# A change to a kernel

A Trainium2 kernel in Tile. Each change is traced through the code before it is run; then its result is given, and at the end why.

## The inputs

From the reference program:

~~~python
D_MODEL = 1024
BATCH = 1
SEQ = 2048
DEPTH = 1
CHUNK = 64
N_META = 16
D_MIX = D_MODEL
HEAD_DIM = 64
LRU_WIDTH = D_MIX // 4
LRU_HEADS = LRU_WIDTH // HEAD_DIM
CONV_A = 4
LRU_C = 8.0
FOX_WIDTH = D_MIX // 2
FOX_HEADS = FOX_WIDTH // HEAD_DIM
Q_BLOCK = 128
RWKV_WIDTH = D_MIX - LRU_WIDTH - FOX_WIDTH
RWKV_HEADS = RWKV_WIDTH // HEAD_DIM
W_RANK = 64
A_RANK = 64
G_RANK = 128
V_RANK = 32
GN_EPS = 64e-5
A_COLS = 2 * LRU_WIDTH
B_COLS = 3 * FOX_WIDTH + FOX_HEADS
C_COLS = 3 * RWKV_WIDTH + W_RANK + A_RANK + G_RANK
D_IN = A_COLS + B_COLS + C_COLS
C_SPLITS = (RWKV_WIDTH, 2 * RWKV_WIDTH, 3 * RWKV_WIDTH, 3 * RWKV_WIDTH + W_RANK, 3 * RWKV_WIDTH + W_RANK + A_RANK)
D_FF = 2816
CONV_F = 3
EPS = 1e-6
kernel_name = "hybrid_lru_fox_rwkv7_stream_block"
~~~

The reference program's inputs, by name, type and shape:

~~~text
x: float32 [1, 2048, 1024]
meta_tokens: float32 [16, 1024]
norm_mix_pre: float32 [1, 1024]
norm_mix_post: float32 [1, 1024]
norm_ffn_pre: float32 [1, 1024]
norm_ffn_post: float32 [1, 1024]
w_in: float32 [1, 1024, 3080]
w_out: float32 [1, 1024, 1024]
lru_conv_w: float32 [1, 4, 256]
lru_conv_b: float32 [1, 256]
lru_gate_a_w: float32 [1, 4, 64, 64]
lru_gate_a_b: float32 [1, 256]
lru_gate_x_w: float32 [1, 4, 64, 64]
lru_gate_x_b: float32 [1, 256]
lru_lambda: float32 [1, 256]
fox_f_bias: float32 [1, 8]
rwkv_mu: float32 [1, 1024]
rwkv_w0: float32 [1, 256]
rwkv_w_up: float32 [1, 64, 256]
rwkv_a0: float32 [1, 256]
rwkv_a_up: float32 [1, 64, 256]
rwkv_g_up: float32 [1, 128, 256]
rwkv_v0: float32 [0, 256]
rwkv_v_down: float32 [0, 256, 32]
rwkv_v_up: float32 [0, 32, 256]
rwkv_k_k: float32 [1, 256]
rwkv_k_a: float32 [1, 256]
rwkv_r_k: float32 [1, 4, 64]
rwkv_ln_w: float32 [1, 256]
rwkv_ln_b: float32 [1, 256]
ffn_up: float32 [1, 1024, 5632]
ffn_conv: float32 [1, 3, 5632]
ffn_down: float32 [1, 2816, 1024]
~~~

## The kernel

This version passes the check below. Parts that the changes do not touch are left out, as marked.

~~~python
from contextlib import ExitStack
import concourse.bass as bass
import concourse.tile as tile
from concourse import mybir
from concourse.masks import make_identity
from concourse._compat import with_exitstack
F32 = mybir.dt.float32
F32R = mybir.dt.float32r
BF16 = mybir.dt.bfloat16
I32 = mybir.dt.int32
AF = mybir.ActivationFunctionType
ALU = mybir.AluOpType
AX = mybir.AxisListType
PSUM = bass.MemoryType.PSUM
DRAM = bass.MemoryType.DRAM
P = 128
D = 1024
KD = D // P
META = 16
SEQ = 2048
T = SEQ + META
EPS = 1e-6
PAD = 64
A_ROWS = 512
C_ROWS = 1024
FF = 2816
NFF = FF // P
class Core:
    def __init__(self, tc, ctx):
        self.tc = tc
        self.nc = tc.nc
        self.ctx = ctx
        self.uid = 0
        nc = self.nc
        self.const = ctx.enter_context(tc.tile_pool(name="const", bufs=1))
        self.ident = self.const.tile([P, P], F32, name="ident")
        make_identity(nc, self.ident[:])
        self.flip = 0
    def n(self, s):
        self.uid += 1
        return f"{s}_{self.uid}"
    def evac(self, out, src):
        self.flip ^= 1
        if self.flip:
            self.nc.scalar.activation(out, src, AF.Copy)
        else:
            self.nc.vector.tensor_copy(out, src)
    def row_bcast(self, vec, name):
        n = vec.shape[0]
        t = self.const.tile([P, n], F32, name=name)
        self.nc.sync.dma_start(t[:], vec.rearrange("(o n) -> o n", o=1).broadcast_to([P, n]))
        return t
RSQRT_SEED = float(0x5F3759DF)
def rsqrt(nc, y, x, t):
    stt = nc.vector.scalar_tensor_tensor
    nc.vector.tensor_scalar(y.bitcast(I32), x.bitcast(I32), -0.5, RSQRT_SEED, op0=ALU.mult, op1=ALU.add)
    for _ in range(3):
        stt(t, y, -0.5, y, op0=ALU.mult, op1=ALU.mult)
        nc.vector.tensor_tensor(t, t, x, op=ALU.mult)
        stt(y, t, 1.5, y, op0=ALU.add, op1=ALU.mult)
def rstd_from(nc, v, ss, width):
    stt = nc.vector.scalar_tensor_tensor
    ms, hx, y, t = (v[:, i : i + 1] for i in range(4))
    nc.vector.tensor_scalar(ms, ss, 1.0 / width, EPS, op0=ALU.mult, op1=ALU.add)
    nc.vector.tensor_scalar(hx, ms, -0.5, None, op0=ALU.mult)
    nc.vector.tensor_scalar(y.bitcast(I32), ms.bitcast(I32), -0.5, RSQRT_SEED, op0=ALU.mult, op1=ALU.add)
    for _ in range(3):
        stt(t, y, hx, y, op0=ALU.mult, op1=ALU.mult)
        stt(y, t, 1.5, y, op0=ALU.add, op1=ALU.mult)
    return y
def rstd_of(core, pool, src, rows, width, junk):
    v = pool.tile([P, 6], F32, tag="rs", name=core.n("rs"))
    ss = v[:rows, 4:5]
    core.nc.scalar.activation(junk, src, AF.Square, accum_out=ss)
    return rstd_from(core.nc, v[:rows], ss, width)
def norm_transpose(core, pool, psum, src, rows, gain, pieces):
    nc = core.nc
    xt = pool.tile([P, D], F32, tag="nt_x", name=core.n("xt"))
    nc.sync.dma_start(xt[:rows], src)
    junk = pool.tile([P, D], BF16, tag="nt_j", name=core.n("xj"), bufs=1)
    rs = rstd_of(core, pool, xt[:rows], rows, D, junk[:rows])
    nc.vector.scalar_tensor_tensor(xt[:rows], xt[:rows], rs, gain[:rows], op0=ALU.mult, op1=ALU.mult)
    for k0 in range(0, KD, 4):
        ps = psum.tile([P, 4, P], F32, tag="mm", name=core.n("pst"))
# ... lines 85 to 93 left out
def split(core, pool, raw, tag, shape, bufs=None):
    nc = core.nc
    kw = {} if bufs is None else {"bufs": bufs}
    hi = pool.tile(shape, F32R, tag=tag + "h", name=core.n(tag + "h"), **kw)
    lo = pool.tile(shape, F32R, tag=tag + "l", name=core.n(tag + "l"), **kw)
    nc.scalar.activation(hi[:], raw, AF.Copy)
    nc.vector.tensor_tensor(lo[:], raw, hi[:], op=ALU.subtract)
    return hi, lo
def mm3(nc, out, ah, al, bh, bl, first, last):
    nc.tensor.matmul(out, ah, bh, start=first, stop=False)
    nc.tensor.matmul(out, ah, bl, start=False, stop=False)
    nc.tensor.matmul(out, al, bh, start=False, stop=last)
def w_in_tokens(part):
    tiles = [(0, META)] + [(META + P * i, P) for i in range(SEQ // P)]
    cuts = ((0, 4, 6), (6, 9, 11), (11, 14, 17))[part]
    return [tiles[a:e] for a, e in zip(cuts, cuts[1:])]
def w_in_norm(core, pools, psum, x, meta, gain, part):
    blocks = []
    for b, tl in enumerate(w_in_tokens(part)):
        t0 = tl[0][0]
        n = sum(r for _, r in tl)
        hi = pools["xn"].tile([P, KD, n], F32R, tag=f"xh{b}", name=core.n("xh"))
        lo = pools["xn"].tile([P, KD, n], F32R, tag=f"xl{b}", name=core.n("xl"))
        blocks.append((t0, n, tl, hi, lo))
    for t0, n, tl, hi, lo in blocks:
        for s, rows in tl:
            src = meta if s < META else x[s - META : s - META + rows, :]
            norm_transpose(core, pools["nt"], psum, src, rows, gain, [(hi, lo, s - t0, 0, rows)])
    return blocks
def w_in_weights(core, pools, w_in, c0):
    raw = pools["w"].tile([P, KD, P], F32, tag="wraw", name=core.n("wraw"), bufs=1)
    core.nc.sync.dma_start(raw[:], w_in[:, c0 : c0 + P].rearrange("(k p) c -> p k c", p=P))
    return split(core, pools["w"], raw[:], "w", [P, KD, P])
def w_in_step(core, pools, psum, weights, block, kind, c0, scr):
    nc = core.nc
    wh, wl = weights
    st = pools["st"]
    t0, n, tl, hi, lo = block
    ps = psum.tile([P, 512], F32, tag="mm", name=core.n("psp"))
    for k in range(KD):
        mm3(nc, ps[:, :n], wh[:, k], wl[:, k], hi[:, k], lo[:, k], k == 0, k == KD - 1)
    if kind in ("q", "k"):
        sc = 0.125 if kind == "q" else 1.0
        r0 = c0 - (512 if kind == "q" else 1024)
        oh = st.tile([P, 400], F32R, tag="sth", name=core.n("sth"))
        ol = st.tile([P, 400], F32R, tag="stl", name=core.n("stl"))
        nc.scalar.activation(oh[:, :n], ps[:, :n], AF.Copy, scale=sc)
        nc.vector.scalar_tensor_tensor(ol[:, :n], ps[:, :n], sc, oh[:, :n], op0=ALU.mult, op1=ALU.subtract)
        nc.sync.dma_start(scr[kind + "h"][r0 : r0 + P, t0 : t0 + n], oh[:, :n].bitcast(F32))
        nc.sync.dma_start(scr[kind + "l"][r0 : r0 + P, t0 : t0 + n], ol[:, :n].bitcast(F32))
        return
    o = st.tile([P, 400], F32, tag="sth", name=core.n("stp"))
    core.evac(o[:, :n], ps[:, :n])
    if kind == "v":
        r0 = c0 - 1536
        pt = psum.tile([P, 4, P], F32, tag="mm", name=core.n("psv"))
        for i, (s, rows) in enumerate(tl):
            nc.tensor.transpose(pt[:rows, i], o[:, s - t0 : s - t0 + rows], core.ident[:])
        ot = st.tile([P, 4, P], F32, tag="stv", name=core.n("stv"), bufs=1)
        i0 = 0
        if tl[0][1] < P:
# ... lines 155 to 157 left out
            i0 = 1
        m = len(tl)
        core.evac(ot[:, i0:m], pt[:, i0:m])
        s = tl[i0][0]
# ... lines 162 to 164 left out
    else:
        r0 = c0 if kind == "a" else c0 - 2056 + A_ROWS
        nc.sync.dma_start(scr["p"][r0 : r0 + P, PAD + t0 : PAD + t0 + n], o[:, :n])
def w_in_gate(core, pools, psum, w_in, blocks, scr):
    nc = core.nc
    c0 = 2048
    raw = pools["w"].tile([P, KD, 8], F32, tag="fraw", name=core.n("fraw"), bufs=1)
    nc.sync.dma_start(raw[:], w_in[:, c0 : c0 + 8].rearrange("(k p) c -> p k c", p=P))
    w = pools["w"].tile([P, KD, P], F32R, tag="wh", name=core.n("fw"))
# ... lines 174 to 176 left out
    for t0, n, tl, hi, lo in blocks:
        ps = psum.tile([P, 512], F32, tag="mm", name=core.n("psf"))
# ... lines 179 to 181 left out
        a = pools["st"].tile([8, 400], F32, tag="sth", name=core.n("fa"))
        nc.scalar.activation(a[:, :n], ps[32:40, :n], AF.Copy)
        o = pools["st"].tile([8, 400], F32, tag="stl", name=core.n("fo"))
        nc.vector.tensor_tensor(o[:, :n], ps[0:8, :n], a[:, :n], op=ALU.add)
        nc.sync.dma_start(scr["f"][:, t0 : t0 + n], o[:, :n])
    yield
def w_in_part(core, pools, psum, w_in, blocks, scr):
    yield from w_in_gate(core, pools, psum, w_in, blocks, scr)
    units = [("c", 2056 + P * i) for i in range(8)] + [("a", P * i) for i in range(4)]
    units += [(s, c + P * i) for s, c in (("k", 1024), ("v", 1536), ("q", 512)) for i in range(4)]
    for kind, c0 in units[:-2]:
        w = w_in_weights(core, pools, w_in, c0)
        for block in blocks:
            w_in_step(core, pools, psum, w, block, kind, c0, scr)
        yield
    last = [(w_in_weights(core, pools, w_in, c0), kind, c0) for kind, c0 in units[-2:]]
    for block in blocks:
        for w, kind, c0 in last:
            w_in_step(core, pools, psum, w, block, kind, c0, scr)
        yield
def scratch(tc, ctx, core):
    dr = ctx.enter_context(tc.tile_pool(name="scr", bufs=1, space=DRAM))
    scr = {
        "p": dr.tile([A_ROWS + C_ROWS, PAD + T], F32, name="scr_p"),
        "v": dr.tile([T, 512], F32, name="scr_v"),
        "f": dr.tile([8, T], F32, name="scr_f"),
        "ch": dr.tile([8, T], F32, name="scr_ch"),
        "cl": dr.tile([8, T], F32, name="scr_cl"),
        "den": dr.tile([8, T], F32, name="scr_den"),
        "rden": dr.tile([8, T], F32, name="scr_rden"),
        "mix": dr.tile([D, T], F32, name="scr_mix"),
        "h": dr.tile([T, D], F32, name="scr_h"),
        "ff": dr.tile([FF, SEQ], F32, name="scr_ff"),
    }
    for s in ("qh", "ql", "kh", "kl"):
        scr[s] = dr.tile([512, T], F32, name="scr_" + s)
    return scr
NH = 8
NKT = 17
NEG = -1e30
MAX_CUTS = [0, 400, 912, 1424, 1936, 2064]
def attn_consts(core):
    nc = core.nc
    c = core.const
    core.future = c.tile([P, P], F32, name="future")
    nc.gpsimd.memset(core.future[:], 0.0)
    nc.gpsimd.affine_select(
        out=core.future[:], in_=core.future[:], compare_op=ALU.is_ge, fill=NEG, base=0,
        pattern=[[-1, P]], channel_multiplier=1,
    )
    core.ones_row = c.tile([1, P], F32, name="ones_row")
    nc.vector.memset(core.ones_row[:], 1.0)
    core.ccol = c.tile([P, NKT, NH], F32, name="ccol")
    nc.vector.memset(core.ccol[:], 0.0)
    core.cref = c.tile([P, NKT, NH], F32, name="cref")
    core.csum = c.tile([NH, 1], F32, name="csum")
    nc.vector.memset(core.csum[:], 0.0)
    core.ones_8 = c.tile([NH, 1], F32, name="ones_8")
    nc.vector.memset(core.ones_8[:], 1.0)
def gate_block(core, R, f_bias, scr, tl):
    nc = core.nc
    t0, n = tl[0][0], sum(r for _, r in tl)
    if t0 == 0:
        core.fb = core.const.tile([NH, 1], F32, name="fb")
        nc.sync.dma_start(core.fb[:], f_bias.rearrange("(h o) -> h o", o=1))
    def new(s, dt=F32):
        return R.t([NH, 400], s, dt)[:, :n]
    x = new("k")
    nc.sync.dma_start(x, scr["f"][:, t0 : t0 + n])
    a = new("r")
    nc.scalar.activation(a, x, AF.Abs, bias=core.fb[:])
    nc.scalar.activation(a, a, AF.Exp, scale=-1.0)
    nc.scalar.activation(a, a, AF.Ln, bias=1.0)
    nc.vector.tensor_scalar(x, x, core.fb[:], 0.0, op0=ALU.add, op1=ALU.min)
    nc.vector.tensor_tensor(x, x, a, op=ALU.subtract)
    c = new("sq")
    nc.vector.tensor_tensor_scan(c, core.ones_8[:].to_broadcast([NH, n]), x, core.csum[:], op0=ALU.mult, op1=ALU.add)
    nc.vector.tensor_copy(core.csum[:], c[:, n - 1 : n])
    ch, cl = new("k", F32R), new("r", F32R)
    nc.scalar.activation(ch, c, AF.Copy, scale=-1.0)
    nc.vector.scalar_tensor_tensor(cl, c, -1.0, ch, op0=ALU.mult, op1=ALU.subtract)
    nc.sync.dma_start(scr["ch"][:, t0 : t0 + n], ch.bitcast(F32))
    nc.sync.dma_start(scr["cl"][:, t0 : t0 + n], cl.bitcast(F32))
    j0 = 0 if t0 == 0 else 1 + (t0 - META) // P
    ps = R.pe()
    for i, (s, rows) in enumerate(tl):
        nc.tensor.transpose(ps[:rows, NH * i : NH * i + NH], c[:, s - t0 : s - t0 + rows], core.ident[:NH, :NH])
        nc.vector.tensor_copy(core.ccol[:rows, j0 + i], ps[:rows, NH * i : NH * i + NH])
    ps = R.pe()
    js = slice(j0, j0 + len(tl))
    w = len(tl) * NH
    nc.tensor.matmul(
        ps[:, :w], core.ones_row[:], core.ccol[0:1, js].rearrange("p j h -> p (j h)"), start=True, stop=True
    )
    nc.vector.tensor_copy(core.cref[:, js].rearrange("p j h -> p (j h)"), ps[:, :w])
class Attn:
    def __init__(self, core, pool, psum, scr):
        self.core, self.pool, self.psum, self.scr = core, pool, psum, scr
        nc = self.nc = core.nc
        self.turn = {"q3": 0, "k2": 0, "v1": 0}
        self.ring = {"q3": [], "k2": [], "v1": []}
        for i in range(2):
            q3 = pool.tile([67, 512], F32R, tag=f"q3_{i}", name=core.n("q3"), bufs=1)
            nc.vector.memset(q3[64:67, :].bitcast(F32), 1.0)
            self.ring["q3"].append(q3)
            k2 = pool.tile([67, T], F32R, tag=f"k2_{i}", name=core.n("k2"), bufs=1)
            nc.vector.memset(k2[64:65, :].bitcast(F32), 1.0)
            self.ring["k2"].append(k2)
            v1 = pool.tile([P, NKT, 65], F32, tag=f"v1_{i}", name=core.n("v1"), bufs=1)
            nc.gpsimd.memset(v1[:, :, 64:65], 1.0)
            self.ring["v1"].append(v1)
    def next(self, s):
        self.turn[s] ^= 1
        return self.ring[s][self.turn[s]]
    def t(self, shape, tag, dt=F32):
        return self.pool.tile(shape, dt, tag=tag, name=self.core.n(tag))
    def ps(self, tag, bufs):
        return self.psum.tile([P, 512], F32, tag=tag, name=self.core.n(tag), bufs=bufs)
    def keys(self, h, nt):
        nc, scr = self.nc, self.scr
        n = META + P * (nt - 1)
        r = slice(64 * h, 64 * h + 64)
        k1 = self.t([P, T], "k1", F32R)
        k2, v1 = self.next("k2"), self.next("v1")
        k1f, k2f = k1[:].bitcast(F32), k2[:].bitcast(F32)
        nc.sync.dma_start(k2f[0:64, :n], scr["kh"][r, :n])
        nc.sync.dma_start(k2f[65:66, :n], scr["ch"][h : h + 1, :n])
        nc.sync.dma_start(k2f[66:67, :n], scr["cl"][h : h + 1, :n])
        nc.sync.dma_start(k1f[0:64, :n], scr["kh"][r, :n])
        nc.sync.dma_start(k1f[64:128, :n], scr["kl"][r, :n])
        nc.sync.dma_start(v1[:META, 0, 0:64], scr["v"][0:META, r])
        nc.sync.dma_start(v1[:, 1:nt, 0:64], scr["v"][META:n, r].rearrange("(j p) d -> p j d", p=P))
        return k1, k2, v1
    def maxima(self, h, b, keys):
        nc, core, scr = self.nc, self.core, self.scr
        k1, k2, v1 = keys
        r = slice(64 * h, 64 * h + 64)
        if b < 0:
            t0, n, qt, ref = 0, META, [(0, META, 0)], 0
        else:
            t0, n, ref = META + 512 * b, 512, 4 * b + 1
            qt = [(P * i, P, META + P * (4 * b + i)) for i in range(4)]
        ts = slice(t0, t0 + n)
        q3 = self.next("q3")
        q1 = self.t([P, 512], "q1", F32R)
        q2 = self.t([65, 512], "q2", F32R)
        nc.sync.dma_start(q3[0:64, :n].bitcast(F32), scr["qh"][r, ts])
        nc.sync.dma_start(q1[0:64, :n].bitcast(F32), scr["qh"][r, ts])
        nc.sync.dma_start(q1[64:128, :n].bitcast(F32), scr["qh"][r, ts])
        nc.sync.dma_start(q2[0:64, :n].bitcast(F32), scr["ql"][r, ts])
        nq = len(qt)
        mc = self.t([P, 4, 6], "mc")
        nc.vector.memset(mc[:], NEG)
        for i, (qo, rows, prior) in enumerate(qt):
            for ci in range(len(MAX_CUTS) - 1):
                a, e = MAX_CUTS[ci], min(MAX_CUTS[ci + 1], prior + rows)
                if a >= e:
                    break
                ps = self.ps("mx", 2)
                nc.tensor.matmul(ps[:rows, : e - a], q3[:, qo : qo + rows], k2[:, a:e], start=True, stop=True)
                full = min(e, prior) - a
                if full > 0:
                    nc.vector.tensor_reduce(mc[:rows, i, ci : ci + 1], ps[:rows, :full], axis=AX.X, op=ALU.max)
                if e == prior + rows:
                    junk = self.t([P, P], "mj")
                    nc.vector.tensor_tensor_reduce(
                        junk[:rows, :rows], ps[:rows, full : full + rows], core.future[:rows, :rows],
                        1.0, NEG, ALU.add, ALU.max, mc[:rows, i, 5:6],
                    )
        sh = self.t([P, 4], "sh")
        rows = qt[0][1]
        nc.vector.tensor_reduce(sh[:rows, :nq], mc[:rows, :nq], axis=AX.X, op=ALU.max)
        nc.vector.tensor_scalar(
            sh[:rows, :nq], sh[:rows, :nq], -1.0, core.cref[:rows, ref, h : h + 1], op0=ALU.mult, op1=ALU.subtract
        )
        ps = self.ps("mx", 2)
        nc.tensor.transpose(ps[:nq, :rows], sh[:rows, :nq], core.ident[:rows, :rows])
        shr = self.t([4, P], "shr", F32R)
        nc.scalar.activation(shr[:nq, :rows], ps[:nq, :rows], AF.Copy)
        nc.sync.dma_start(q2[64:65, :n].bitcast(F32), shr[:nq, :rows].bitcast(F32))
        bias = self.t([P, NKT], "bias")
        nc.vector.tensor_scalar(
            bias[:], core.ccol[:, :, h], -1.0, core.cref[:, ref, h : h + 1], op0=ALU.mult, op1=ALU.add
        )
        return q1, q2, bias
    def weights(self, h, b, keys, queries):
        nc, core, scr = self.nc, self.core, self.scr
        k1, k2, v1 = keys
        q1, q2, bias = queries
        if b < 0:
            t0, n = 0, META
            kt = [(0, 0, META, 0, True)]
        else:
            t0, n = META + 512 * b, 512
            kt = [(0, 0, META, 0, False)] + [(j, META + P * (j - 1), P, 0, False) for j in range(1, 4 * b + 1)]
            kt += [(4 * b + 1 + i, META + P * (4 * b + i), P, P * i, True) for i in range(4)]
        ts = slice(t0, t0 + n)
        po = self.psum.tile([65, 512], F32, tag="pv", name=core.n("po"), bufs=1)
        for jj, (j, ks, rows, c0, diag) in enumerate(kt):
            w = n - c0
            ps = self.ps("sc", 2)
            nc.tensor.matmul(ps[:rows, :w], k1[:, ks : ks + rows], q1[:, c0:n], start=True, stop=False)
            nc.tensor.matmul(ps[:rows, :w], k2[0:65, ks : ks + rows], q2[:, c0:n], start=False, stop=True)
            p = self.pool.tile([P, 512], F32, tag="p", name=core.n("p"), bufs=3)
            nc.scalar.activation(p[:rows, :w], ps[:rows, :w], AF.Exp, bias=bias[:rows, j : j + 1])
            if diag:
                nc.gpsimd.affine_select(
                    out=p[:rows, :rows], in_=p[:rows, :rows], compare_op=ALU.is_ge, fill=0.0, base=0,
                    pattern=[[1, rows]], channel_multiplier=-1,
                )
            nc.tensor.matmul(po[:, c0:n], v1[:rows, j], p[:rows, :w], start=jj == 0, stop=jj == len(kt) - 1)
        o = self.t([65, 512], "o")
        core.evac(o[:, :n], po[:, :n])
        nc.sync.dma_start(scr["den"][h : h + 1, ts], o[64:65, :n])
        g = n // 16
        dcol = self.t([16, 32], "dcol")
        nc.sync.dma_start(dcol[:, :g], scr["den"][h, ts].rearrange("(p c) -> p c", c=g))
        nc.vector.reciprocal(dcol[:, :g], dcol[:, :g])
        nc.sync.dma_start(scr["rden"][h, ts].rearrange("(p c) -> p c", c=g), dcol[:, :g])
        rb = self.t([64, 512], "rb")
        nc.sync.dma_start(rb[:, :n], scr["rden"][h : h + 1, ts].broadcast_to([64, n]))
        nc.vector.tensor_tensor(o[0:64, :n], o[0:64, :n], rb[:, :n], op=ALU.mult)
        nc.sync.dma_start(scr["mix"][256 + 64 * h : 256 + 64 * h + 64, ts], o[0:64, :n])
    def run(self):
        last = None
        for half in range(2):
            for h in range(NH):
                keys = self.keys(h, 9 if half == 0 else 17)
                for b in ([-1, 0, 1] if half == 0 else [2, 3]):
                    step = (h, b, keys, self.maxima(h, b, keys))
                    if last:
                        self.weights(*last)
                    last = step
        self.weights(*last)
def columns(core, pool, psum, vecs, name, out=None):
    nc = core.nc
    total = sum(v.shape[0] for v in vecs)
    if out is None:
        out = core.const.tile([P, total], F32, name=name)
    at = 0
    rows = pool.tile([P, P], F32, tag="colrows", name=core.n("rows"))
    todo = list(vecs)
    done = 0
    while todo:
        v = todo.pop(0)
        k = min(v.shape[0], P - at)
        nc.sync.dma_start(rows[at : at + k, :], v[0:k, :])
        at += k
        if k < v.shape[0]:
            todo.insert(0, v[k:, :])
        if at == P or not todo:
            ps = psum.tile([P, 512], F32, tag="ae", bufs=1, name=core.n("pscol"))
            nc.tensor.transpose(ps[:, :at], rows[:at, :], core.ident[:at, :at])
            nc.vector.tensor_copy(out[:, done : done + at], ps[:, :at])
            done += at
            at = 0
            if todo:
                rows = pool.tile([P, P], F32, tag="colrows", name=core.n("rows"))
    return out
def r128(v):
    return v.rearrange("(r p) -> r p", p=P)
KAPPA = 0.6065306597126334
CH = 64
GN_EPS = 64e-5
C0R = A_ROWS
def rwkv_consts(core, pool, psum, w):
    nc = core.nc
    c = core.const
    col = columns(
        core, pool, psum,
# ... lines 452 to 456 left out
    om = c.tile([P, 16], F32, name="rwkv_om")
# ... lines 458 to 460 left out
    for i, s in enumerate(("k_a", "w0", "a0")):
        h = om[:, 10 + 2 * i : 12 + 2 * i]
        nc.vector.tensor_scalar(h, k[s], 0.5, None, op0=ALU.mult)
        k[s + "_h"] = h
    up = c.tile([P, 256], F32, name="wa_up")
    nc.sync.dma_start(up[0:64, :], w["w_up"])
    nc.sync.dma_start(up[64:128, :], w["a_up"])
    gup = c.tile([P, 256], F32, name="g_up")
    nc.sync.dma_start(gup[:], w["g_up"])
    k["up"], k["gup"] = up, gup
    bones = c.tile([P, P], F32, name="bones")
# ... lines 472 to 475 left out
    gat = c.tile([P, 2, 4], F32, name="gat")
    nc.vector.memset(gat[:], 0.0)
    spr = c.tile([4, 2, P], F32, name="spr")
    ps = psum.tile([P, 512], F32, tag="ae", bufs=1, name=core.n("psspr"))
# ... lines 480 to 485 left out
    mask = c.tile([P, P], F32, name="rmask")
    nc.vector.memset(mask[:], 1.0)
    for r in range(2):
        for strict in range(2):
            blk = mask[64 * r : 64 * r + 64, 64 * strict : 64 * strict + 64]
            nc.gpsimd.affine_select(
                out=blk, in_=blk, compare_op=ALU.is_ge, fill=0.0, base=-strict, pattern=[[1, 64]], channel_multiplier=-1
            )
    k["mask"] = mask
    mu1 = c.tile([64, 32], F32, name="rmask1")
    nc.vector.memset(mu1[:], 0.0)
    nc.vector.memset(mu1[:, 0:16], 1.0)
    for q in range(2):
        blk = mu1[32 * q : 32 * q + 32, :]
        nc.gpsimd.affine_select(
            out=blk, in_=blk, compare_op=ALU.is_ge, fill=0.0, base=-16, pattern=[[0, 32]], channel_multiplier=1
        )
    k["mask1"] = mu1
    id2 = c.tile([P, 64], F32, name="id2")
# ... lines 505 to 507 left out
    rst = c.tile([P, 8 * CH], F32, name="rst")
# ... lines 509 to 511 left out
    k["st"] = c.tile([P, 2, 64], F32, name="rstate")
    nc.vector.memset(k["st"][:], 0.0)
    u1 = c.tile([P, 256], F32, name="unit1")
    nc.vector.memset(u1[:], 0.0)
    nc.vector.memset(u1[:, 0:256:17], 1.0)
    u2 = c.tile([P, 128], F32, name="unit2")
# ... lines 518 to 522 left out
class Rwkv:
    BLOCKS = 9
    @staticmethod
    def start(b):
        return META - CH + 4 * CH * b
    def __init__(self, core, pool, dpool, psum, scr, k):
        self.core, self.pool, self.dpool, self.psum, self.scr, self.k = core, pool, dpool, psum, scr, k
        self.nc = core.nc
    def t(self, shape, tag, dt=F32, bufs=1):
        return self.pool.tile(shape, dt, tag="rw_" + tag, name=self.core.n("rw" + tag), bufs=bufs)
    def ps(self):
        return self.psum.tile([P, 512], F32, tag="at", name=self.core.n("rps"), bufs=2)
    def pe(self):
        return self.psum.tile([P, 512], F32, tag="ae", name=self.core.n("eps"), bufs=1)
    def raw(self, row, c0, c1):
        raw = self.t([P, 2, 260], "raw", bufs=2)[:, :, : c1 - c0]
        self.nc.sync.dma_start(raw, self.scr["p"][row : row + 2 * P, c0:c1].rearrange("(p r) t -> r p t", p=2))
        return raw
    def mixed(self, row, col, c0, n, outs):
        nc, k = self.nc, self.k
        raw = self.raw(C0R + row, c0 - 1, c0 + n)
        v = lambda t: t.rearrange("p (c t) -> p c t", t=CH)
        for p, out in enumerate(outs):
            cc = slice(col + p, col + p + 1)
            nc.scalar.activation(out, v(raw[:, p, 1:]), AF.Copy, scale=k["omu"][:, cc])
            nc.vector.scalar_tensor_tensor(out, v(raw[:, p, :n]), k["mu"][:, cc], out, op0=ALU.mult, op1=ALU.add)
    def block(self, b):
        nch = 4 if b < 8 else 1
        n = CH * nch
        m2 = 2 * nch
        c0 = PAD + self.start(b)
        nc, k = self.nc, self.k
        tt = nc.vector.tensor_tensor
        stt = nc.vector.scalar_tensor_tensor
        flat = lambda t: t.rearrange("p c t -> p (c t)")
        half = lambda t, p: t[:, p * nch : (p + 1) * nch]
        pcol = lambda s, p: k[s][:, p : p + 1]
        wa = self.t([P, nch, CH], "wa")
        sg = self.t([P, nch, CH], "sg", bufs=2)
        self.mixed(768, 6, c0, n, [wa[:], sg[:]])
        nc.scalar.activation(wa[0:64], wa[0:64], AF.Tanh)
        nc.scalar.activation(sg[:], sg[:], AF.Tanh, scale=0.5)
        nc.gpsimd.tensor_scalar(sg[:], sg[:], 0.5, 0.5, op0=ALU.mult, op1=ALU.add)
        kt = self.t([P, m2, CH], "k")
        self.mixed(256, 2, c0, n, [half(kt, 0), half(kt, 1)])
        e = self.t([P, 4, m2, CH], "e")
        sig, cs, e1, av = (e[:, i] for i in range(4))
        for p in range(2):
            cs_ = slice(P * p, P * p + P)
            ps = self.pe()
            nc.tensor.matmul(ps[:, :n], k["up"][0:64, cs_], flat(wa[:])[0:64], start=True, stop=True)
            nc.scalar.activation(flat(half(sig, p)), ps[:, :n], AF.Tanh, scale=0.5, bias=pcol("w0_h", p))
        nc.gpsimd.tensor_scalar(sig, sig, 0.5, 0.5, op0=ALU.mult, op1=ALU.add)
        for p in range(2):
            cs_ = slice(P * p, P * p + P)
            ps = self.pe()
            nc.tensor.matmul(ps[:, :n], k["up"][64:128, cs_], flat(wa[:])[64:128], start=True, stop=True)
            nc.scalar.activation(flat(half(av, p)), ps[:, :n], AF.Tanh, scale=0.5, bias=pcol("a0_h", p))
        sq = self.t([P, m2, CH], "sq")
        for p in range(2):
            nc.scalar.activation(half(sq, p), half(kt, p), AF.Square, scale=pcol("k_k", p))
        ps = self.pe()
# ... lines 585 to 595 left out
        nc.scalar.activation(e1, cs, AF.Exp, scale=-KAPPA)
        nc.scalar.activation(e2, sig, AF.Exp, scale=-KAPPA)
        nc.scalar.activation(e3, cs, AF.Exp, scale=KAPPA)
# ... lines 599 to 632 left out
    def chunks(self, b, nch, sg, rav, bk, bkh, wc, bon):
        nc, k, core = self.nc, self.k, self.core
# ... lines 635 to 637 left out
        sc = self.t([P, ni, 192], "sc")
        w3 = self.t([P, ni, P], "w3")
        mask = k["mask"][:].rearrange("p (o t) -> p o t", o=1)
        for c0 in range(0, m2, 4):
# ... lines 642 to 658 left out
        da = self.dpool.tile([16, 4, 16, 16], F32, tag="da", name=core.n("da"))
        dx = self.dpool.tile([16, 4, 16, 16], F32, tag="dx", name=core.n("dx"))
# ... lines 661 to 703 left out
        def small(o, lhsT, rhs, lo_out, lo_in):
            nc.tensor.matmul(
                o[lo_out : lo_out + 32], lhsT[lo_in : lo_in + 32], rhs[lo_in : lo_in + 32], start=True, stop=True,
                tile_position=(lo_in, lo_out),
            )
# ... lines 709 to 770 left out
        st = self.t([P, nch + 1, 2, 64], "st")
        nc.vector.tensor_copy(st[:, 0], k["st"][:])
# ... lines 773 to 782 left out
        nc.vector.tensor_copy(k["st"][:], st[:, nch])
        yield
        ntl = -(-nch // 2)
        R_ = min(P, CH * nch)
# ... lines 787 to 808 left out
        nc.vector.tensor_reduce(ss, v4(osq), axis=AX.X, op=ALU.add)
# ... lines 810 to 838 left out
def lru_consts(core, pool, psum, w):
# ... lines 840 to 848 left out
    for g in ("ga_w", "gx_w"):
        t = c.tile([P, 2, P], F32, name="lru_" + g)
# ... lines 851 to 855 left out
    v = pool.tile([P, 6, 2], F32, tag="lruv", name="lruv")
    e, s, s2, acc, t, pos = (v[:, i] for i in range(6))
    nc.scalar.activation(e, lam, AF.Abs)
    nc.scalar.activation(e, e, AF.Exp, scale=-1.0)
# ... lines 860 to 870 left out
    rate = c.tile([P, 3, 2], F32, name="lru_rate")
# ... lines 872 to 875 left out
    k["h"] = c.tile([P, 2], F32, name="lru_h")
# ... lines 877 to 882 left out
    c0 = PAD + t0
    tt = nc.vector.tensor_tensor
    stt = nc.vector.scalar_tensor_tensor
    def tl(s):
        return R.t([P, 2, 256], s)[:, :, :n]
# ... lines 888 to 899 left out
        ps = R.pe()
# ... lines 901 to 903 left out
        ps = R.pe()
        nc.tensor.matmul(ps[:, :n], k["gx_w"][:, p], up, start=True, stop=True)
        nc.scalar.activation(g[:, p], ps[:, :n], AF.Tanh, scale=0.5, bias=k["rate"][:, 2, pc])
    nc.scalar.activation(r, r, AF.Tanh, scale=0.5)
# ... lines 908 to 928 left out
    nc.scalar.activation(y, y, AF.Tanh, scale=0.7978845608028654)
# ... lines 930 to 933 left out
def w_out_load(core, pool, w_out):
    nc = core.nc
    wh = pool.tile([P, KD, D], F32R, tag="woh", name="woh", bufs=1)
    wl = pool.tile([P, KD, D], F32R, tag="wol", name="wol", bufs=1)
    for k in range(KD):
        raw = pool.tile([P, D], F32, tag="wx", name=core.n("woraw"))
        nc.sync.dma_start(raw[:], w_out[k * P : (k + 1) * P, :])
        nc.scalar.activation(wh[:, k], raw[:], AF.Copy)
        nc.vector.tensor_tensor(wl[:, k], raw[:], wh[:, k], op=ALU.subtract)
    return wh, wl
def w_out_tile(core, pool, psum, scr, w, x, meta, gain, s, rows):
    nc = core.nc
    wh, wl = w
    mx = pool.tile([P, KD, P], F32, tag="mx", name=core.n("mx"), bufs=1)
    nc.sync.dma_start(mx[:, :, :rows], scr["mix"][:, s : s + rows].rearrange("(k p) t -> p k t", p=P))
    mh, ml = split_cols(core, pool, mx, rows)
    xt = pool.tile([P, D], F32, tag="wx", name=core.n("wx"))
    nc.sync.dma_start(xt[:rows], meta[s : s + rows, :] if s < META else x[s - META : s - META + rows, :])
    halves = []
    for c in range(2):
        ps = psum.tile([P, 512], F32, tag="wo", name=core.n("pswo"))
# ... lines 955 to 960 left out
def add_normed(core, pool, halves, rows, gain, x, tag):
    nc = core.nc
    v = pool.tile([P, 8], F32, tag=tag + "rs2", name=core.n("rs2"))
    s0, s1 = v[:rows, 4:5], v[:rows, 5:6]
    ys = [pool.tile([P, 512], F32, tag=tag + "j", name=core.n("wj")) for c in range(2)]
# ... lines 966 to 974 left out
def split_cols(core, pool, raw, rows):
    nc = core.nc
    hi = pool.tile([P, KD, P], F32R, tag="mh", name=core.n("mh"))
    lo = pool.tile([P, KD, P], F32R, tag="ml", name=core.n("ml"))
    nc.scalar.activation(hi[:, :, :rows], raw[:, :, :rows], AF.Copy)
    nc.vector.tensor_tensor(lo[:, :, :rows], raw[:, :, :rows], hi[:, :, :rows], op=ALU.subtract)
    return hi, lo
HALO = 2
FFN_TILES = [(0, HALO)] + [(HALO + P * i, P) for i in range(SEQ // P)]
FBLK = 410
HELD = 3
def ffn_blocks(pools, core, first):
    out = []
    for i, pool in enumerate(pools, first):
        hi = pool.tile([P, KD, FBLK + HALO], F32R, tag="hh", name=core.n("hh"))
        lo = pool.tile([P, KD, FBLK + HALO], F32R, tag="hl", name=core.n("hl"))
        out.append((FBLK * i, min(FBLK, SEQ - FBLK * i), hi, lo))
    return out
def ffn_norm(core, pool, psum, scr, s, rows, gain, blocks):
    pieces = []
    for b0, n, hi, lo in blocks:
        a, e = max(s, b0), min(s + rows, b0 + n + HALO)
        if a < e:
            pieces.append((hi, lo, a - b0, a - s, e - a))
    if pieces:
        t0 = s + META - HALO
        norm_transpose(core, pool, psum, scr["h"][t0 : t0 + rows, :], rows, gain, pieces)
def ffn_up_weights(core, raws, pool, w_up, j):
    ws = []
    for u in range(2):
        c0 = FF * u + P * j
        raw = raws.tile([P, KD, P], F32, tag="uraw", name=core.n("uraw"))
        core.nc.sync.dma_start(raw[:], w_up[:, c0 : c0 + P].rearrange("(k p) c -> p k c", p=P))
        ws.append(split(core, pool, raw[:], f"u{u}", [P, KD, P]))
    return ws
def ffn_up_step(core, pool, psum, scr, ws, cw, j, block):
# ... lines 1011 to 1014 left out
    for u in range(2):
        wh, wl = ws[u]
        ps = psum.tile([P, 512], F32, tag="mm", name=core.n("psu"))
        for k in range(KD):
            mm3(nc, ps[:, :m], wh[:, k], wl[:, k], hi[:, k, :m], lo[:, k, :m], k == 0, k == KD - 1)
        y = pool.tile([P, FBLK], F32, tag=f"uy{u}", name=core.n("uy"))
        cc = u * NFF + j
        nc.scalar.activation(y[:, :n], ps[:, 2:m], AF.Copy, scale=cw[:, 88 + cc : 89 + cc])
        for i in (1, 0):
            nc.vector.scalar_tensor_tensor(
                y[:, :n], ps[:, i : n + i], cw[:, 44 * i + cc : 44 * i + cc + 1], y[:, :n], op0=ALU.mult, op1=ALU.add
            )
        ys.append(y)
    nc.scalar.activation(ys[0][:, :n], ys[0][:, :n], AF.Gelu_apprx_tanh)
    nc.vector.tensor_tensor(ys[1][:, :n], ys[0][:, :n], ys[1][:, :n], op=ALU.mult)
    nc.sync.dma_start(scr["ff"][P * j : P * j + P, b0 : b0 + n], ys[1][:, :n])
def ffn_up(core, raws, pool, psum, scr, w_up, cw, first, rest):
    def two(j, groups):
        ws = [(i, ffn_up_weights(core, raws, pool, w_up, i)) for i in (j, j + 1)]
        for group in groups:
            for i, w in ws:
                for block in group:
                    ffn_up_step(core, pool, psum, scr, w, cw, i, block)
                    yield
    blocks = first + rest
    yield from two(0, [first, rest])
    for j in range(2, NFF - 2):
        ws = ffn_up_weights(core, raws, pool, w_up, j)
        for block in blocks:
            ffn_up_step(core, pool, psum, scr, ws, cw, j, block)
    yield from two(NFF - 2, [[block] for block in blocks])
def ffn_down_load(core, wpools, pool, w_down):
    nc = core.nc
    ws = []
    for j in range(NFF):
        wpool = wpools[j]
        wh = wpool.tile([P, D], F32R, tag=f"dwh{j}", name=core.n("dwh"))
        wl = wpool.tile([P, D], F32R, tag=f"dwl{j}", name=core.n("dwl"))
        for c in range(2):
            cs = slice(512 * c, 512 * c + 512)
            raw = pool.tile([P, 512], F32, tag="draw", name=core.n("draw"))
            nc.sync.dma_start(raw[:], w_down[P * j : P * j + P, cs])
            nc.scalar.activation(wh[:, cs], raw[:], AF.Copy)
            nc.vector.tensor_tensor(wl[:, cs], raw[:], wh[:, cs], op=ALU.subtract)
        ws.append((wh, wl))
    return ws
def ffn_down(core, pool, psum, scr, ws, gain, out):
    nc = core.nc
    JB = 4
    n = SEQ // P
    groups = [(0, 1, 2)] + [(i,) for i in range(3, n)]
    for group in groups:
        acc = {i: [psum.tile([P, 512], F32, tag=f"dn{c}", name=core.n("psd")) for c in range(2)] for i in group}
        for j0 in range(0, NFF, JB):
            m = min(JB, NFF - j0)
            for i in group:
                raw = pool.tile([P, JB, P], F32, tag="fraw", name=core.n("fraw"))
# ... lines 1072 to 1075 left out
                fh = pool.tile([P, JB, P], F32R, tag="fh", name=core.n("fh"))
                fl = pool.tile([P, JB, P], F32R, tag="fl", name=core.n("fl"))
                nc.scalar.activation(fh[:, :m], raw[:, :m], AF.Copy)
                nc.vector.tensor_tensor(fl[:, :m], raw[:, :m], fh[:, :m], op=ALU.subtract)
                for jj in range(m):
                    j = j0 + jj
                    wh, wl = ws[j]
                    for c in range(2):
                        cs = slice(512 * c, 512 * c + 512)
                        mm3(nc, acc[i][c][:], fh[:, jj], fl[:, jj], wh[:, cs], wl[:, cs], j == 0, j == NFF - 1)
        for i in group:
            hx = pool.tile([P, D], F32, tag="hx", name=core.n("hx"), bufs=1)
            nc.sync.dma_start(hx[:], scr["h"][META + P * i : META + P * i + P, :])
            add_normed(core, pool, acc[i], P, gain, hx, "d")
            nc.sync.dma_start(out[P * i : P * i + P, :], hx[:])
_INS = [
# ... lines 1092 to 1096 left out
_OUTS = [((1, SEQ, D), "float32")]
@with_exitstack
def hybrid_block_kernel(ctx: ExitStack, tc: tile.TileContext, args, out):
    a = {s: v[0] if s != "meta_tokens" else v for s, v in args.items()}
    nc = tc.nc
    core = Core(tc, ctx)
    scr = scratch(tc, ctx, core)
    x, meta = a["x"], a["meta_tokens"]
    out = out[0]
    base = core.const
    def run(gen):
        for _ in gen:
            pass
    def pool(es, name, bufs, **kw):
        return es.enter_context(tc.tile_pool(name=name, bufs=bufs, **kw))
    right = {"side": "right"}
    early = {"reuse_waits": "tile"}
    def spread(pl, vec, name):
        t = pl.tile([P, D], F32, name=name)
        nc.sync.dma_start(t[:], vec.rearrange("(o n) -> o n", o=1).broadcast_to([P, D]))
        return t
    cw = base.tile([P, 3 * 2 * NFF], F32, name="ffn_cols")
    with ExitStack() as p1:
        core.const = pool(p1, "const1", 1)
        dp = pool(p1, "dp", 2, space=DRAM)
        rec = ExitStack()
        ps_rw = pool(rec, "ps_rw", 3, space=PSUM, **right)
        gp = pool(rec, "gp", 1, **right)
        rp = pool(rec, "rp", 1, **right)
        with ExitStack() as p1a:
            ps_mm = pool(p1a, "ps_mm", 5, space=PSUM)
            g_pre = spread(pool(p1a, "gpre", 1), a["norm_mix_pre"], "g_pre")
            pools = {"xn": pool(p1a, "xn", 1), "nt": pool(p1a, "nt", 3), "w": pool(p1a, "w", 2), "st": pool(p1a, "st", 2)}
            for part in range(3):
                blocks = w_in_norm(core, pools, ps_mm, x, meta, g_pre, part)
                if part == 0:
                    zeros = core.const.tile([P, PAD], F32, name="zeros")
                    nc.vector.memset(zeros[:], 0.0)
                    for r in range(0, A_ROWS + C_ROWS, P):
                        nc.gpsimd.dma_start(scr["p"][r : r + P, 0:PAD], zeros[:])
                run(w_in_part(core, pools, ps_mm, a["w_in"], blocks, scr))
                if part == 0:
                    attn_consts(core)
# ... lines 1140 to 1150 left out
                            "ga_b": a["lru_gate_a_b"], "gx_w": a["lru_gate_x_w"], "gx_b": a["lru_gate_x_b"],
                            "lam": a["lru_lambda"],
                        },
                    )
                    columns(core, gp, ps_rw, [a["ffn_conv"].rearrange("i (r p) -> (i r) p", p=P)], "", cw)
                    R = Rwkv(core, rp, dp, ps_rw, scr, rk)
                for blk in blocks:
                    gate_block(core, R, a["fox_f_bias"], scr, blk[2])
                for b in ((0, 1), (2, 3, 4), (5, 6, 7, 8))[part]:
                    run(lru_block(core, R, scr, lk, b))
                    run(R.block(b))
        rec.close()
        with ExitStack() as p1b:
            Attn(core, pool(p1b, "ap", 2), pool(p1b, "ps_at", 1, space=PSUM), scr).run()
    with ExitStack() as p3:
        ps_f = pool(p3, "ps_f", 3, space=PSUM, **early)
        ps_n = pool(p3, "ps_n", 2, space=PSUM, **early)
# ... lines 1168 to 1170 left out
        hp = [pool(p3, f"hp{i}", 1, **early) for i in range(HELD)]
        with ExitStack() as p2:
            ps_wo = pool(p2, "ps_wo", 3, space=PSUM, **right)
            wp = pool(p2, "wp", 2, **right)
# ... lines 1175 to 1177 left out
            for i, (f, rows) in enumerate(FFN_TILES):
                w_out_tile(core, wp, ps_wo, scr, w, x, meta, g_post, f + META - HALO, rows)
                if i > 1:
                    ffn_norm(core, np_, ps_n, scr, *FFN_TILES[i - 2], g_fpre, first)
            for i in range(len(FFN_TILES) - 2, len(FFN_TILES)):
                ffn_norm(core, np_, ps_n, scr, *FFN_TILES[i], g_fpre, first)
        hp = [pool(p3, f"hp{i}", 1, **early) for i in range(HELD, -(-SEQ // FBLK))]
        rest = ffn_blocks(hp, core, HELD)
        up = pool(p3, "up", 2, **early)
        steps = ffn_up(core, raws, up, ps_f, scr, a["ffn_up"], cw, first, rest)
        for i, (f, rows) in enumerate(t for t in FFN_TILES if sum(t) > FBLK * HELD):
            if i % 2 == 0:
                next(steps)
            ffn_norm(core, np_, ps_n, scr, f, rows, g_fpre, rest)
        run(steps)
    with ExitStack() as p4:
        ps_d = pool(p4, "ps_d", 3, space=PSUM, **early)
        raw = pool(p4, "dr", 2, **early)
# ... lines 1196 to 1200 left out
def kernel(**inputs):
# ... lines 1202 to 1208 left out
    for name in _INS:
        a = _np.ascontiguousarray(inputs[name])
        arrays[f"in_{name}_dram"] = a
        args[name] = nc.dram_tensor(
            f"in_{name}_dram", a.shape, _mybir.dt.from_np(a.dtype), kind="ExternalInput"
        ).ap()
    shape, dtype = _OUTS[0]
    out = nc.dram_tensor("out_0_dram", shape, _mybir.dt.from_np(_np.dtype(dtype)), kind="ExternalOutput").ap()
    with _tile.TileContext(nc, schedule_with_timeline_sim=True) as tc:
        hybrid_block_kernel(tc, args, out)
    r = _run(nc, [arrays], core_ids=[0])
    return r.results[0]["out_0_dram"]
~~~

## The check

Each version is built for the chip and then run in the instruction-level simulator with its race detector on. The run must end, and the outputs must be finite and agree with the reference within bounds. A version can fail by a data race, a semaphore race, a deadlock, NaN or inf, wrong values, a read of memory that it has not written, or a refusal by the build. The simulator fills memory that was never written with NaN and refuses most reads of bytes that still belong to an earlier tile. Tile gives a tile its slot at its first write; tiles of one tag take their slots in the order in which the code first writes them, while other ready work may be reordered; a deadlock over slots is found when the kernel is built. The race detector takes semaphore waits and drains, with what follows from them, as order. Queue order serves between TensorE's matmuls and transposes, except in the row-tile case below; on another engine it does not order a compute instruction's write after an earlier compute instruction's read, whatever the distance. It also counts as data races, when nothing orders them, two engines on one PSUM bank and 32-partition quadrant, reads included; two matmuls from different row tiles of one tiling mode into one bank and quadrant; and two Pool instructions in which different Q7 cores both read or both write the same 16 partitions, the cores being counted from each operand's start partition. A wait on an engine's compute instruction covers its earlier compute instructions. Most reads of SBUF or PSUM bytes last written under another tensor's name are refused, padding included.

## Change 1, to the kernel above

~~~diff
--- before.py
+++ after.py
@@ -278,12 +278,15 @@
     def __init__(self, core, pool, psum, scr):
         self.core, self.pool, self.psum, self.scr = core, pool, psum, scr
         nc = self.nc = core.nc
-        self.turn = {"q3": 0, "k2": 0, "v1": 0}
-        self.ring = {"q3": [], "k2": [], "v1": []}
-        for i in range(2):
+        self.clock, self.later = 0, []
+        self.turn = {"k2": 0, "v1": 0, "q3": 0}
+        self.ring = {"k2": [], "v1": [], "q3": []}
+        for i in range(self.AHEAD + 1):
             q3 = pool.tile([67, 512], F32R, tag=f"q3_{i}", name=core.n("q3"), bufs=1)
             nc.vector.memset(q3[64:67, :].bitcast(F32), 1.0)
             self.ring["q3"].append(q3)
+            if i > 1:
+                continue
             k2 = pool.tile([67, T], F32R, tag=f"k2_{i}", name=core.n("k2"), bufs=1)
             nc.vector.memset(k2[64:65, :].bitcast(F32), 1.0)
             self.ring["k2"].append(k2)
@@ -291,10 +294,10 @@
             nc.gpsimd.memset(v1[:, :, 64:65], 1.0)
             self.ring["v1"].append(v1)
     def next(self, s):
-        self.turn[s] ^= 1
+        self.turn[s] = (self.turn[s] + 1) % len(self.ring[s])
         return self.ring[s][self.turn[s]]
-    def t(self, shape, tag, dt=F32):
-        return self.pool.tile(shape, dt, tag=tag, name=self.core.n(tag))
+    def t(self, shape, tag, dt=F32, bufs=2):
+        return self.pool.tile(shape, dt, tag=tag, name=self.core.n(tag), bufs=bufs)
     def ps(self, tag, bufs):
         return self.psum.tile([P, 512], F32, tag=tag, name=self.core.n(tag), bufs=bufs)
     def keys(self, h, nt):
@@ -323,8 +326,8 @@
             qt = [(P * i, P, META + P * (4 * b + i)) for i in range(4)]
         ts = slice(t0, t0 + n)
         q3 = self.next("q3")
-        q1 = self.t([P, 512], "q1", F32R)
-        q2 = self.t([65, 512], "q2", F32R)
+        q1 = self.t([P, 512], "q1", F32R, self.AHEAD + 1)
+        q2 = self.t([65, 512], "q2", F32R, self.AHEAD + 1)
         nc.sync.dma_start(q3[0:64, :n].bitcast(F32), scr["qh"][r, ts])
         nc.sync.dma_start(q1[0:64, :n].bitcast(F32), scr["qh"][r, ts])
         nc.sync.dma_start(q1[64:128, :n].bitcast(F32), scr["qh"][r, ts])
@@ -341,13 +344,14 @@
                 nc.tensor.matmul(ps[:rows, : e - a], q3[:, qo : qo + rows], k2[:, a:e], start=True, stop=True)
                 full = min(e, prior) - a
                 if full > 0:
-                    nc.vector.tensor_reduce(mc[:rows, i, ci : ci + 1], ps[:rows, :full], axis=AX.X, op=ALU.max)
+                    self.reduced = nc.vector.tensor_reduce(mc[:rows, i, ci : ci + 1], ps[:rows, :full], axis=AX.X, op=ALU.max)
                 if e == prior + rows:
                     junk = self.t([P, P], "mj")
                     nc.vector.tensor_tensor_reduce(
                         junk[:rows, :rows], ps[:rows, full : full + rows], core.future[:rows, :rows],
                         1.0, NEG, ALU.add, ALU.max, mc[:rows, i, 5:6],
                     )
+                yield None
         sh = self.t([P, 4], "sh")
         rows = qt[0][1]
         nc.vector.tensor_reduce(sh[:rows, :nq], mc[:rows, :nq], axis=AX.X, op=ALU.max)
@@ -358,13 +362,19 @@
         nc.tensor.transpose(ps[:nq, :rows], sh[:rows, :nq], core.ident[:rows, :rows])
         shr = self.t([4, P], "shr", F32R)
         nc.scalar.activation(shr[:nq, :rows], ps[:nq, :rows], AF.Copy)
-        nc.sync.dma_start(q2[64:65, :n].bitcast(F32), shr[:nq, :rows].bitcast(F32))
-        bias = self.t([P, NKT], "bias")
+        nc.scalar.dma_start(q2[64:65, :n].bitcast(F32), shr[:nq, :rows].bitcast(F32))
+        bias = self.t([P, NKT], "bias", bufs=self.AHEAD + 1)
         nc.vector.tensor_scalar(
             bias[:], core.ccol[:, :, h], -1.0, core.cref[:, ref, h : h + 1], op0=ALU.mult, op1=ALU.add
         )
-        return q1, q2, bias
-    def weights(self, h, b, keys, queries):
+        yield q1, q2, bias
+    @staticmethod
+    def pieces(b):
+        if b < 0:
+            return 1
+        ends = [META + P * (4 * b + i + 1) for i in range(4)]
+        return sum(sum(a < e for a in MAX_CUTS[:-1]) for e in ends)
+    def weights(self, h, b, keys, queries, fill):
         nc, core, scr = self.nc, self.core, self.scr
         k1, k2, v1 = keys
         q1, q2, bias = queries
@@ -378,6 +388,10 @@
         ts = slice(t0, t0 + n)
         po = self.psum.tile([65, 512], F32, tag="pv", name=core.n("po"), bufs=1)
         for jj, (j, ks, rows, c0, diag) in enumerate(kt):
+            if jj:
+                with core.tc.issue_after(pv.ins):
+                    fill((jj + 1) / len(kt))
+            self.tick()
             w = n - c0
             ps = self.ps("sc", 2)
             nc.tensor.matmul(ps[:rows, :w], k1[:, ks : ks + rows], q1[:, c0:n], start=True, stop=False)
@@ -389,30 +403,47 @@
                     out=p[:rows, :rows], in_=p[:rows, :rows], compare_op=ALU.is_ge, fill=0.0, base=0,
                     pattern=[[1, rows]], channel_multiplier=-1,
                 )
-            nc.tensor.matmul(po[:, c0:n], v1[:rows, j], p[:rows, :w], start=jj == 0, stop=jj == len(kt) - 1)
+            pv = nc.tensor.matmul(po[:, c0:n], v1[:rows, j], p[:rows, :w], start=jj == 0, stop=jj == len(kt) - 1)
         o = self.t([65, 512], "o")
         core.evac(o[:, :n], po[:, :n])
         nc.sync.dma_start(scr["den"][h : h + 1, ts], o[64:65, :n])
         g = n // 16
         dcol = self.t([16, 32], "dcol")
         nc.sync.dma_start(dcol[:, :g], scr["den"][h, ts].rearrange("(p c) -> p c", c=g))
-        nc.vector.reciprocal(dcol[:, :g], dcol[:, :g])
-        nc.sync.dma_start(scr["rden"][h, ts].rearrange("(p c) -> p c", c=g), dcol[:, :g])
         rb = self.t([64, 512], "rb")
-        nc.sync.dma_start(rb[:, :n], scr["rden"][h : h + 1, ts].broadcast_to([64, n]))
-        nc.vector.tensor_tensor(o[0:64, :n], o[0:64, :n], rb[:, :n], op=ALU.mult)
-        nc.sync.dma_start(scr["mix"][256 + 64 * h : 256 + 64 * h + 64, ts], o[0:64, :n])
+        def invert():
+            nc.vector.reciprocal(dcol[:, :g], dcol[:, :g])
+            nc.sync.dma_start(scr["rden"][h, ts].rearrange("(p c) -> p c", c=g), dcol[:, :g])
+            nc.sync.dma_start(rb[:, :n], scr["rden"][h : h + 1, ts].broadcast_to([64, n]))
+        def scale():
+            nc.vector.tensor_tensor(o[0:64, :n], o[0:64, :n], rb[:, :n], op=ALU.mult)
+            nc.sync.dma_start(scr["mix"][256 + 64 * h : 256 + 64 * h + 64, ts], o[0:64, :n])
+        self.later += [(self.clock + self.DELAY, invert), (self.clock + 2 * self.DELAY, scale)]
+    DELAY = 5
+    def tick(self):
+        self.clock += 1
+        while self.later and self.later[0][0] <= self.clock:
+            with self.core.tc.issue_after(self.reduced.ins):
+                self.later.pop(0)[1]()
+    AHEAD = 2
     def run(self):
-        last = None
+        ready = []
         for half in range(2):
             for h in range(NH):
                 keys = self.keys(h, 9 if half == 0 else 17)
                 for b in ([-1, 0, 1] if half == 0 else [2, 3]):
-                    step = (h, b, keys, self.maxima(h, b, keys))
-                    if last:
-                        self.weights(*last)
-                    last = step
-        self.weights(*last)
+                    gen, total, out = self.maxima(h, b, keys), self.pieces(b), []
+                    def fill(share, gen=gen, total=total, out=out):
+                        while len(out) < min(total, share * total):
+                            out.append(next(gen))
+                    if len(ready) == self.AHEAD:
+                        self.weights(*ready.pop(0), fill)
+                    fill(1.0)
+                    ready.append((h, b, keys, next(gen)))
+        for step in ready:
+            self.weights(*step, lambda share: None)
+        for _, f in self.later:
+            f()
 def columns(core, pool, psum, vecs, name, out=None):
     nc = core.nc
     total = sum(v.shape[0] for v in vecs)
~~~

### Trace

1. The hunks, in order.
 - `__init__`: `clock`, `later`; ring `q3` grows from 2 to `AHEAD + 1` = 3 tiles; `k2` and `v1` stay at 2.
 - `next`: modulo instead of xor.
 - `t`: new `bufs` argument, default 2.
 - `maxima`: tags `q1`, `q2`, `bias` get 3 slots; `self.reduced` is kept; `yield None` per piece; the shift DMA into `q2[64:65]` moves to the ACT queue; the result is yielded.
 - `pieces(b)`: counts the yields.
 - `weights`: `fill` under `issue_after(pv.ins)`, then `tick()` per key tile; reciprocal and scaling become the closures `invert` and `scale`, appended to `later` at +5 and +10 ticks.
 - `tick`: runs due closures under `issue_after(self.reduced.ins)`.
 - `run`: weights run two steps behind maxima.

2. Ring `k2`/`v1` and tag `k1` (2 slots) against a lag of two steps. Could `keys(h)` overwrite head h-2 while its weights are unwritten? In half 1, steps are (h,2),(h,3). When `keys(h)` runs, `ready` holds (h-1,2),(h-1,3); (h-2,3) was popped in step (h-1,3). In half 0 `ready` holds (h-1,0),(h-1,1). At the change of half it holds (7,0),(7,1). Every reader of head h-2 is already traced, and Tile orders the new writes behind them. Two are enough.

3. Tags `q1`, `q2`, `bias`. With maxima of step i being traced, i-2 is in `weights` and i-1 waits, making three live tiles in three slots. Step i-3 has no reader left to trace. For `q3`, `next` gives 1, 2, 0; the rows 64:67 of all three tiles are memset to 1.0 before use. These counts fit.

4. Does `pieces(b)` match the generator? For b=-1 the loop does a=0, e=16, yields once, then 400 >= 16 breaks: 1. For b=0 the ends are 144, 272, 400, 528, giving 1+1+1+2 = 5. At end 400 the cut 400 is not below 400, and the generator breaks there too. For b=3 the ends are 1680, 1808, 1936, 2064: 4+4+4+5 = 17, equal to the trips of the generator. After `fill(1.0)`, `next(gen)` therefore reaches the tuple.

5. Operands. `nc.scalar.dma_start` is an HWDGE issue from ACT, with equal dtypes and SBUF on both sides, which the Trainium skill's DMA page allows. PSUM tags stay at mx 2, sc 2, pv 1: five banks. SBUF growth is one q3, one q1 and one q2 tile, about 6 KiB, plus a small bias tile; the whole of the const pool is not visible, so no sum is formed. `self.reduced` exists before any closure runs, because b=0 maxima reduce before the first weights.

6. Now the delayed closures. `o = self.t([65, 512], "o")` has 2 slots. Its first write is `core.evac(o[:, :n], po[:, :n])` at the end of `weights`; its last accessors are the multiply and the mix DMA in `scale`, ten ticks later. Is each `scale` traced before the second next `o` is first written? `kt` lengths are 1 for b=-1, 5 for b=0, 9 for b=1, 13 and 17 for b=2, 3.

7. The clock by hand, with W0=(0,-1), W1=(0,0), W2=(0,1), W3=(1,-1), W4=(1,0), W5=(1,1).
 - W0 ends at 1: adds invert0@6, scale0@11.
 - W1 covers 2..6: invert0 at 6; adds invert1@11, scale1@16.
 - W2 covers 7..15: scale0 and invert1 at 11; adds invert2@20, scale2@25. `o2` takes the slot of `o0`, already released.
 - W3 is tick 16: scale1 at 16, then `o3` takes the slot of `o1`; adds invert3@21, scale3@26.
 - W4 covers 17..21: invert2 at 20. At 21 the head is scale2@25, so nothing runs. Then the evac into `o4` is traced.
 At that point `o2` and `o3` hold both slots, and neither `scale` has been traced. The gap after a b=1 step is 1+5 = 6 ticks, against the 10 needed.

8. Can the scheduler bring scale2 forward and still free the slot? Its data inputs would permit it: invert2 is traced at 20. What else holds it is the edge in `tick`. Scale2 runs at tick 25, the fourth tick of W5 (22..30), inside `issue_after(self.reduced.ins)`. Its `nc.vector.tensor_tensor` is on VectorE, the engine of the reduce, so it is queued behind that reduce.

9. Which reduce is that? W5 is popped while maxima of step 7 = (2,0) are filled, total 5. At jj=1, `fill(2/9)` has limit 1.11, so two pieces are traced; at jj=2 limit 1.67 adds none; at jj=3 limit 2.22 adds the third. The first piece has prior 16, e = 144, full = 16, so it reduces; the next two have full 144 and 272 and reduce too. `self.reduced` at tick 25 is thus the third piece's reduce. Its mx matmul was traced under `issue_after(pv.ins)` with pv of W5 at jj=2, so that matmul follows W5's pv.

10. What does W5's pv need? It writes `po` of tag `pv`, `bufs=1`. That slot is free only after W4's `po` has been read by `core.evac(o[:, :n], po[:, :n])`, which is the first write of `o4`. The loop closes:
 - evac into `o4` waits for the slot of `o2`;
 - `o2` is released after scale2;
 - scale2 follows the third reduce of step 7;
 - that reduce needs its mx matmul, which follows W5's pv;
 - W5's pv needs the `pv` slot, held until the evac into `o4`.
 No reordering can help, since each link is a data, slot or explicit order edge. Taking `o3`'s slot instead fails alike: scale3 is traced later still (26), behind a W5-era reduce. Tiles of one tag keep code order, so a later `o` cannot jump in.

11. The remaining tags. `dcol4` needs `dcol2`, whose last accessors are in invert2, traced at 20: free. `rb` is first written inside `invert`; rb4 comes after scale2 in the list. `p` has 3 slots, all accessors traced in place. The final drain `for _, f in self.later` runs the rest in order. Nothing else in these pieces fails earlier.

12. Weighing: the only fault found is the slot cycle on tag `o`, first met at the end of weights for head 1, block 0. It is independent of schedule and appears when the kernel is built, before any simulated value exists. The forecast is a deadlock over slots.

Verdict before the run: it deadlocks (chance of passing: 5 in 100).

### Result

The version deadlocked.

~~~text
DeadlockException: Deadlock detected!
Tile k1_1707_11380 (needed by I-11384, InstDMACopy from kernel.py::313) is waiting for a slot of tag 'k1' of pool 'ap' (bufs=2); all of that tag's slots are held by k1_1531_10871, k1_1619_11123.
Tile q1_1687_11328 (needed by I-11331, InstDMACopy from kernel.py::332) is waiting for a slot of tag 'q1' of pool 'ap' (bufs=3); all of that tag's slots are held by q1_1599_11071, q1_1623_11138, q1_1646_11204.
Tile q2_1688_11329 (needed by I-11333, InstDMACopy from kernel.py::334) is waiting for a slot of tag 'q2' of pool 'ap' (bufs=3); all of that tag's slots are held by q2_1600_11072, q2_1624_11139, q2_1647_11205.
Tile o_1636_11181 (needed by I-11182, InstActivation from kernel.py::45) is waiting for a slot of tag 'o' of pool 'ap' (bufs=2); all of that tag's slots are held by o_1586_11039, o_1596_11065.
Tile bias_1706_11378 (needed by I-11379, InstTensorScalarPtr from kernel.py::367) is waiting for a slot of tag 'bias' of pool 'ap' (bufs=3); all of that tag's slots are held by bias_1618_11121, bias_1642_11195, bias_1680_11310.
Tile mc_1713_11401 (needed by I-11402, InstMemset from kernel.py::337) is waiting for a slot of tag 'mc' of pool 'ap' (bufs=2); all of that tag's slots are held by mc_1648_11210, mc_1689_11334.
Tile po_1643_11197 (needed by I-11203, InstMatmult from kernel.py::406) is waiting for a slot of tag 'pv' of pool 'ps_at' (bufs=1); all of that tag's slots are held by po_1620_11131.
Tile p_1660_11247 (needed by I-11248, InstActivation from kernel.py::400) is waiting for a slot of tag 'p' of pool 'ap' (bufs=3); all of that tag's slots are held by p_1645_11201, p_1654_11225, p_1656_11231.
Tile sc_1664_11264 (needed by I-11265, InstMatmult from kernel.py::397) is waiting for a slot of tag 'sc' of pool 'ps_at' (bufs=2); all of that tag's slots are held by sc_1659_11244, sc_1661_11255.
[cut]
~~~

## Trying a fix

Steps 7 and 10 found it: `o_1636` (head 1, block 0) waits while `o_1586` and `o_1596` hold both slots of tag `o`, and `po_1643` waits on `po_1620`. Three slots are needed, which keeps `DELAY` and `AHEAD` unchanged.

~~~diff
--- before.py
+++ after.py
@@ -405,5 +405,5 @@
                 )
             pv = nc.tensor.matmul(po[:, c0:n], v1[:rows, j], p[:rows, :w], start=jj == 0, stop=jj == len(kt) - 1)
-        o = self.t([65, 512], "o")
+        o = self.t([65, 512], "o", bufs=3)
         core.evac(o[:, :n], po[:, :n])
         nc.sync.dma_start(scr["den"][h : h + 1, ts], o[64:65, :n])
~~~

Three consecutive steps take at least 1 + 5 + 9 = 15 ticks, so `scale` of step k-3, due after 10, is traced before the evacuation of step k. Tag `dcol` needs `invert` of step k-2: 5 ticks against at least 6. `rb` is written only after the preceding `scale`. The extra slot costs 2 KiB per partition in pool `ap`. A race hidden by the deadlock remains the main risk, and a small one. Chance of passing: 90 in 100.

The patched version passed the check.

The run confirms that three slots of `o` suffice and shows no space refusal or second fault; the patched version was not run on a chip. The patch cures the fault for 2 KiB per partition, keeping `AHEAD`, `DELAY` and both `issue_after` edges. "5 ticks against at least 6" holds for blocks 0 and 1; `invert3` sits behind scale2@25 and runs 9 ticks after W3, against 14, so `dcol` still fits.

## Why change 1 failed

A slot frees only after its tile's last accessor. The message and the code show that accessor ordered, through the `issue_after` edges and the single `pv` slot, behind the very write that waits for the slot. The earlier kernel also had two `o` slots and one `pv` slot. There the multiply and the mix DMA were traced in the same call of `weights` as the evac, with no added edge, so the release of the slot waited on nothing from a later step.

On a chip. The build stops while the instructions are being ordered, so no program exists and nothing reaches a chip.

The trace in hindsight. The forecast was right, and steps 7 to 10 decided it. The piece counts of step 9, the ticks 20, 25, 21 and 26 and the `kt` lengths 1, 5, 9 hold. The pass with a third slot bears out step 11: no other tag closes a cycle. Step 5 left the SBUF total open; neither the failing build nor the patched version was refused for space.

To carry over. When a tile's last use is deferred into a later step, count how many of its tag are first written before that use is traced, and follow the deferred work back over its `issue_after`, data and slot edges to see whether the path passes through an instruction that waits for the same slot.
